# A change to a kernel

A Trainium2 kernel in Tile. Each change is traced through the code before it is run; then its result is given, and at the end why.

## The inputs

From the reference program:

~~~python
D_MODEL = 1024
BATCH = 1
SEQ = 512
DEPTH = 1
DEC_BATCH = 8
DEC_SEQ = 8
PAST_LEN = 1024
PAGE_SIZE = 128
HEAD_DIM = 64
NSA_WIDTH = D_MODEL // 2
GMLP_WIDTH = D_MODEL - NSA_WIDTH
NSA_HEADS = NSA_WIDTH // HEAD_DIM
NSA_KV_HEADS = 2
GQA_GROUP = NSA_HEADS // NSA_KV_HEADS
KV_DIM = NSA_KV_HEADS * HEAD_DIM
N_KV_STREAMS = 4
N_BRANCH = 3
CMP_BLOCK = 32
CMP_STRIDE = 16
CMP_HIDDEN = 128
SLC_BLOCK = 64
N_SELECT = 16
WINDOW = 512
QUERY_BLOCK = 128
FORCE_SCORE = 1e9
GMLP_GROUPS = GMLP_WIDTH // 64
GMLP_GROUP_DIM = GMLP_WIDTH // GMLP_GROUPS
CHUNK = 128
D_FF = 4 * D_MODEL
IN_COLS = NSA_WIDTH + N_KV_STREAMS * KV_DIM + 2 * KV_DIM + N_BRANCH * NSA_HEADS + 2 * GMLP_WIDTH
EPS = 1e-6
kernel_name = 'nsa_gmlp_hybrid_step'
_first_inputs = setup_inputs
_narrow_inputs = setup_inputs
~~~

## The kernel

This version passes the check below. Parts that the changes do not touch are left out, as marked.

~~~python
import itertools
import math
from contextlib import ExitStack
import numpy as np
import concourse.bacc as bacc
import concourse.bass as bass
import concourse.tile as tile
from concourse import mybir
from concourse.bass_utils import run_bass_kernel_spmd
F32 = mybir.dt.float32
F32R = mybir.dt.float32r
BF = mybir.dt.bfloat16
I32 = mybir.dt.int32
AF = mybir.ActivationFunctionType
ALU = mybir.AluOpType
AX = mybir.AxisListType.X
PSUM = bass.MemoryType.PSUM
D = 1024
NP = 512
NT = 576
NEG = -1.0e30
EPS = 1e-6
GC = math.sqrt(2.0 / math.pi)
_CONSTS = {}
def _build_consts():
# ... lines 26 to 28 left out
    def add(name, a):
        a = np.asarray(a, np.float32)
        full = np.zeros((128, a.shape[1]), np.float32)
        full[: a.shape[0]] = a
        blocks.append((name not in kept, name, full))
# ... lines 34 to 63 left out
    for _, name, a in blocks:
        _CONSTS[name] = (o, a.shape[1])
        o += a.shape[1]
    return np.concatenate([b[2] for b in blocks], 1), sum(b[2].shape[1] for b in blocks if not b[0])
CONST_ARRAY, NKEEP = _build_consts()
NCONST = CONST_ARRAY.shape[1]
def bcast(ap, dims):
    return bass.AP(tensor=ap.tensor, offset=ap.offset, ap=[list(ap.ap[0])] + [list(d) for d in dims])
def body(tc, I, O):
    nc = tc.nc
    ctx = ExitStack()
    with ctx:
        _body(ctx, tc, nc, I, O)
def _body(ctx, tc, nc, I, O):
    act, dve, pool, pe, sp = nc.scalar, nc.vector, nc.gpsimd, nc.tensor, nc.sync
    def mm(out, lhsT, rhs, start, stop, first_in_bank=True):
        pe.matmul(out, lhsT, rhs, start=start, stop=stop, skip_group_check=not first_in_bank)
    def cpy(e, out, src, scale=None):
        if e == 'A':
            act.activation(out, src, AF.Copy, **({} if scale is None else dict(scale=scale)))
        elif scale is None:
            (pool if e == 'P' else dve).tensor_copy(out, src)
        else:
            (pool if e == 'P' else dve).tensor_scalar(out, src, scale, None, op0=ALU.mult)
    def split(hi, lo, src, eng=dve):
        act.activation(hi, src, AF.Copy)
        eng.tensor_tensor(lo, src, hi.bitcast(F32), op=ALU.subtract)
    keep = ctx.enter_context(tc.tile_pool(name="keep", bufs=1))
    cst = keep.tile([128, NKEEP], F32, name="cst")
    sp.dma_start(cst, I["consts"][:, :NKEEP])
    cst2_ = []
    def C(name, rows=128):
        o, w = _CONSTS[name]
        return cst[:rows, o:o + w] if o < NKEEP else cst2_[0][:rows, o - NKEEP:o - NKEEP + w]
    ident = C("ident")
    identb = keep.tile([128, 128], BF, name="identb")
    dve.tensor_copy(identb, ident)
    winb = keep.tile([128, 584], BF, name="winb")
    newb = keep.tile([128, 8], BF, name="newb")
    mhalf = keep.tile([128, 1], F32, name="mhalf")
    dve.memset(mhalf, -0.5)
    zero = keep.tile([128, 4], F32, name="zero")
    dve.memset(zero, 0.0)
    OTs = keep.tile([128, 8, 64], F32, name="OTs")
    xin = [I["x_prompt"].rearrange("b s d -> (b s) d")[t * 128:(t + 1) * 128] for t in range(4)]
    xin.append(I["x_sample"].rearrange("b s d -> (b s) d"))
    tsz = [128, 128, 128, 128, 64]
    pools = {}
    def load_unit(pool_, src, n, tag="w", eng=dve):
        raw = pools['wraw'].tile([128, 512], F32, name="raw", tag="raw")
        sp.dma_start(raw[:, :n], src)
        u = pool_.tile([128, 2, 512], F32R, name="wu", tag=tag)
        split(u[:, 0, :n], u[:, 1, :n], raw[:, :n], eng)
        return u
    def rstd_of(pool_, ss, n, rows):
        ms = pool_.tile([128, 1], F32, name="ms", tag="ms")
        dve.tensor_scalar(ms[:rows], ss[:rows], 1.0 / n, EPS, op0=ALU.mult, op1=ALU.add)
        r = pool_.tile([128, 1], F32, name="rstd", tag="rstd")
        pool.tensor_tensor(r[:rows], ms[:rows], mhalf[:rows], op=ALU.pow)
        return r
    def norm_transpose(pool_, ps, tag, x, t, gb, hi, lo, st, first=False):
        rows = tsz[t]
        xn = pool_.tile([128, D], F32, name="xn", tag="xn")
        ss = pool_.tile([128, 1], F32, name="ss", tag="ss")
        hv = [slice(h * 512, h * 512 + 512) for h in range(2)]
        if first:
            s2 = pool_.tile([128, 2], F32, name="ss2", tag="ss2")
            for h in range(2):
                act.activation(xn[:rows, hv[h]], x[:rows, hv[h]], AF.Square, accum_out=s2[:rows, h:h + 1])
            dve.tensor_tensor(ss[:rows], s2[:rows, 0:1], s2[:rows, 1:2], op=ALU.add)
        else:
            act.activation(xn[:rows], x, AF.Square, accum_out=ss[:rows])
        r = rstd_of(pool_, ss, D, rows)
        if not first:
            dve.scalar_tensor_tensor(xn[:rows], x, r[:rows], gb[:rows], op0=ALU.mult, op1=ALU.mult)
        for g in range(2):
            if first:
                dve.scalar_tensor_tensor(xn[:rows, hv[g]], x[:rows, hv[g]], r[:rows], gb[:rows, hv[g]],
                                         op0=ALU.mult, op1=ALU.mult)
            p = ps.tile([128, 4, 128], F32, name="ptr", tag=tag)
            for k in range(4):
                kk = g * 4 + k
                pe.transpose(p[:, k, :rows], xn[:rows, kk * 128:(kk + 1) * 128], ident[:rows, :rows])
            sl = slice(t * 128, t * 128 + rows)
            split(hi[:, g * 4:g * 4 + 4, sl], lo[:, g * 4:g * 4 + 4, sl], p[:, :, :rows])
        if t == 4:
            act.activation(st[:, :, 0:64], hi[:, :, 512:576].bitcast(F32), AF.Copy)
            dve.tensor_copy(st[:, :, 64:128], lo[:, :, 512:576].bitcast(F32))
    def bload(pool_, src, n, name, rows=128):
        g = pool_.tile([rows, n], F32, name=name, bufs=1)
        sp.dma_start(g, bass.AP(tensor=src.tensor, offset=src.offset, ap=[[0, rows], [1, n]]))
        return g
    samp = ctx.enter_context(tc.tile_pool(name="samp", bufs=1, side="right"))
    qzh = samp.tile([128, 4 * 192], F32R, name="qzh")
    qzl = samp.tile([128, 4 * 192], F32R, name="qzl")
    kTn_h = samp.tile([128, 2, 64], F32R, name="kTn_h")
    kTn_l = samp.tile([128, 2, 64], F32R, name="kTn_l")
    gts = samp.tile([128, 4, 3], F32, name="gts")
    w2z = samp.tile([128, 2, 192], F32, name="w2z")
    b2c = samp.tile([128, 2], F32, name="b2c")
    b2r = samp.tile([128, 2, 64], F32, name="b2r")
    b1p = samp.tile([128, 2, 2], F32, name="b1p")
    idx = samp.tile([128, 8], I32, name="idx")
    cot = ctx.enter_context(ExitStack())
    OTp = cot.enter_context(tc.tile_pool(name="otp", bufs=1, side="right")).tile([128, 8, NP], F32, name="OTp")
    cps, cd, cpq, ccs, ckr = (ctx.enter_context(ExitStack()) for _ in range(5))
    pst = cps.enter_context(tc.tile_pool(name="pst", bufs=3, space=PSUM))
    psm = cps.enter_context(tc.tile_pool(name="psm", bufs=5, space=PSUM))
    c3 = cd
    inp = c3.enter_context(tc.tile_pool(name="inp", bufs=1))
    AH = inp.tile([128, 8, NT], F32R, name="AH")
    AL = inp.tile([128, 8, NT], F32R, name="AL")
    AST = inp.tile([128, 8, 128], F32R, name="AST")
    ev = c3.enter_context(tc.tile_pool(name="ev", bufs=1))
    wp = c3.enter_context(tc.tile_pool(name="wp", bufs=4))
    pools['wraw'] = c3.enter_context(tc.tile_pool(name="wraw", bufs=4))
    w_in = I["w_in"][0]
    def tok_step(p, t, k, u, n):
        if t < 4:
            sl = slice(t * 128, (t + 1) * 128)
            mm(p[:, :n], AH[:, k, sl], u[:, 0, :n], k == 0, False)
            mm(p[:, :n], AH[:, k, sl], u[:, 1, :n], False, False)
            mm(p[:, :n], AL[:, k, sl], u[:, 0, :n], False, k == 7)
        else:
            mm(p[:, :n], AST[:, k, :], u[:, 0, :n], k == 0, False)
            mm(p[:, :n], AST[:, k, :], u[:, 1, :n], False, k == 7)
    def tok_mm(c0, n, hook=None, eng=dve):
        ps_ = [psm.tile([128, 512], F32, name="pd", tag="mm") for t in range(5)]
        for k in range(8):
            u = load_unit(wp, w_in[k * 128:(k + 1) * 128, c0:c0 + n], n, eng=eng)
            for t in range(5):
                tok_step(ps_[t], t, k, u, n)
            if hook:
                hook(k)
        return ps_
    def halves(p, n):
        tmp = ev.tile([64, 512], F32, name="htmp", tag="htmp")
        act.activation(tmp[:, :n], p[64:128, :n], AF.Copy)
        return tmp
    pqkv = cpq.enter_context(tc.tile_pool(name="pqkv", bufs=1, side="right", reuse_waits="tile"))
    Ksh = pqkv.tile([128, 2, 32 + NP], F32R, name="Ksh")
    Ksl = pqkv.tile([128, 2, 32 + NP], F32R, name="Ksl")
    Kwh = pqkv.tile([128, 2, NP], F32R, name="Kwh")
    Kwl = pqkv.tile([128, 2, NP], F32R, name="Kwl")
    Vs = pqkv.tile([128, 2, 4, 2, 2, 64], F32R, name="Vs")
    Vc = pqkv.tile([32, 2, 2, 64], F32R, name="Vc")
    gtp = pqkv.tile([128, 4, 24], F32, name="gtp")
    causb = pqkv.tile([128, 128], BF, name="causb")
    cmpb = pqkv.tile([128, 128], BF, name="cmpb")
    kvp_out = O["kvp"].rearrange("l b s c h d -> (l b s) (c h d)")
    winp_out = O["winp"].rearrange("l b s c h d -> (l b s) (c h d)")
    early = ccs.enter_context(tc.tile_pool(name="early", bufs=1, side="right", reuse_waits="tile"))
    cst2 = early.tile([128, NCONST - NKEEP], F32, name="cst2")
    cst2_.append(cst2)
    kraw = ckr.enter_context(tc.tile_pool(name="kraw", bufs=1, side="right", reuse_waits="tile"))
    kv = kraw.tile([128, 4, 512], F32, name="kv")
    wn = kraw.tile([128, 4, 256], F32, name="wn")
    kvs = kraw.tile([64, 512], F32, name="kvs")
    wins = kraw.tile([64, 256], F32, name="wins")
    def ev_kv(t, p):
        if t < 4:
            act.activation(kv[:, t], p, AF.Copy)
            sp.dma_start(kvp_out[t * 128:(t + 1) * 128], kv[:, t])
            vs = kv[:, t, 384:512].rearrange("p (h d) -> p h d", h=2)
            split(Vs[:, 0, t, :, 0, :], Vs[:, 0, t, :, 1, :], vs)
        else:
            tmp = halves(p, 512)
            dve.tensor_tensor(kvs, p[0:64], tmp, op=ALU.add)
            sp.dma_start(O["kvs"].rearrange("l b s c h d -> (l b s) (c h d)"), kvs)
    def ev_win(t, p):
        rows = tsz[t]
        if t < 4:
            act.activation(wn[:, t], p[:, :256], AF.Copy)
            sp.dma_start(winp_out[t * 128:(t + 1) * 128], wn[:, t])
            vs = wn[:, t, 128:256].rearrange("p (h d) -> p h d", h=2)
            split(Vs[:, 1, t, :, 0, :], Vs[:, 1, t, :, 1, :], vs)
            th = ev.tile([128, 24], F32, name="th", tag="th")
            act.activation(th, p[:, 256:280], AF.Tanh, scale=0.5)
            dve.tensor_scalar(gtp[:, t], th, 0.5, 0.5, op0=ALU.mult, op1=ALU.add)
        else:
            tmp = halves(p, 280)
            z = ev.tile([64, 512], F32, name="zs", tag="z")
# ... lines 246 to 248 left out
            for b in range(8):
                pool.dma_start(ws_out[b, 504:512], wins[b * 8:(b + 1) * 8])
            th = ev.tile([64, 24], F32, name="ths", tag="ths")
            act.activation(th, z[:, 256:280], AF.Tanh, scale=0.5)
            gt = ev.tile([64, 24], F32, name="gt", tag="gt")
            dve.tensor_scalar(gt, th, 0.5, 0.5, op0=ALU.mult, op1=ALU.add)
            pg = pst.tile([128, 4, 24], F32, name="pg", tag="tr")
# ... lines 256 to 258 left out
            gm = ev.tile([128, 4, 3, 8], F32, name="gm", tag="gm")
# ... lines 260 to 265 left out
    with ExitStack() as c4:
        wp0 = c4.enter_context(tc.tile_pool(name="wp0", bufs=4, side="right", reuse_waits="tile"))
        n1 = c4.enter_context(tc.tile_pool(name="n1", bufs=2, side="right", reuse_waits="tile"))
        x = []
        us = []
        for t in range(5):
            x.append(n1.tile([128, D], F32, name="x", tag="x", bufs=5))
            w = D // 2 if t == 0 else D
            for c in range(0, D, w):
                sp.dma_start(x[t][:tsz[t], c:c + w], xin[t][:, c:c + w])
            if t == 0:
                g1 = bload(n1, I["ln1_g"], D, "g1")
                norm_transpose(n1, pst, "tr", x[t], t, g1, AH, AL, AST, True)
            for k in (2 * t, 2 * t + 1):
                if k < 8:
                    us.append(load_unit((wp, wp0)[k % 2], w_in[k * 128:(k + 1) * 128, 512:1024], 512))
        for t in range(5):
            if t:
                norm_transpose(n1, pst, "tr", x[t][:tsz[t]], t, g1, AH, AL, AST)
            p = psm.tile([128, 512], F32, name="pd", tag="mm")
            for k in range(8):
                tok_step(p, t, k, us[k], 512)
            ev_kv(t, p)
    sp.dma_start(cst2, I["consts"][:, NKEEP:])
    for dst, name in ((causb, "causal"), (cmpb, "cmpmask"), (winb, "winmask"), (newb, "newmask")):
        pool.tensor_copy(dst, C(name))
    ptt = early.tile([8, 8], I32, name="ptt")
    sp.dma_start(ptt, I["page_table"].rearrange("b g -> g b"), allow_slow_non_contiguous=True)
    ptf = early.tile([8, 8], F32, name="ptf")
    dve.tensor_copy(ptf, ptt)
    pidx = pst.tile([128, 512], F32, name="pidx", tag="tr")
# ... lines 297 to 299 left out
    b1c = early.tile([128, 2], F32, name="b1c")
    posr = early.tile([32, 128], F32, name="posr")
    post = early.tile([128, 2, 2, 8], F32, name="post")
    pool.memset(w2z, 0.0)
    sp.dma_start(posr, I["cmp_pos"][0].rearrange("k (c s) d -> (k c) (s d)", s=2))
    sp.dma_start(w2z[:, :, 64:128], I["cmp_w2"][0].rearrange("k p d -> p k d"))
    sp.dma_start(b1c, I["cmp_b1"][0].rearrange("k p -> p k"), allow_slow_non_contiguous=True)
    for hh in range(2):
        sp.dma_start(b2c[hh * 64:hh * 64 + 64, :], I["cmp_b2"][0].rearrange("k p -> p k"),
                       allow_slow_non_contiguous=True)
    b2 = I["cmp_b2"]
    sp.dma_start(b2r, bass.AP(tensor=b2.tensor, offset=b2.offset, ap=[[0, 128], [64, 2], [1, 64]]))
    ppos = pst.tile([128, 512], F32, name="ppos", tag="tr")
    pe.transpose(ppos[:, :32], posr, ident[:32, :32])
    dve.tensor_copy(post, ppos[:, :32].rearrange("p (k r c) -> p k r c", k=2, r=2))
    w1raw = ckr.enter_context(tc.tile_pool(name="kw1", bufs=1, side="right", reuse_waits="tile")).tile(
        [128, 2, 16, 128], F32, name="w1raw")
    cp = ckr.enter_context(tc.tile_pool(name="cp", bufs=1, side="right", reuse_waits="tile"))
    cpw = ckr.enter_context(tc.tile_pool(name="cpw", bufs=1, side="right", reuse_waits="tile"))
    sp.dma_start(w1raw, I["cmp_w1"][0].rearrange("k (c p) m -> p k c m", p=128))
    def turn_keys(src, col, kh_, kl_, c0):
        p = pst.tile([128, 512], F32, name="pk", tag="tr")
        for t in range(4):
            pe.transpose(p[:, t * 128:(t + 1) * 128], src[:, t, col:col + 128], ident)
        for h in range(2):
            r, o = slice(h * 64, h * 64 + 64), slice(64 - h * 64, 128 - h * 64)
            cs = slice(c0, c0 + 512)
            act.activation(kh_[r, h, cs], p[r], AF.Copy)
            act.activation(kh_[o, h, cs], p[r], AF.Copy)
            for x in (r, o):
                dve.tensor_tensor(kl_[x, h, cs], p[r], kh_[r, h, cs].bitcast(F32), op=ALU.subtract)
    turn_keys(kv, 256, Ksh, Ksl, 32)
    X, pc, gel = [], [], []
    for st in range(2):
        x_ = cp.tile([128, 8, 66], F32, name=f"X{st}")
        p = pst.tile([128, 512], F32, name="pkc", tag="tr")
# ... lines 336 to 343 left out
    def compress_prompt(k):
        st = k // 4
        if k % 4 == 0:
            pc.append(pst.tile([128, 512], F32, name="pc", tag="tr"))
        for c in (2 * (k % 4), 2 * (k % 4) + 1):
            for r in range(2):
                mm(pc[st][:, :65], w1raw[:, st, r * 8 + c, :], X[st][:, c * 66 + r:c * 66 + r + 65],
                   c == 0 and r == 0, c == 7 and r == 1)
        if k % 4 == 3:
            dve.tensor_scalar(b1p[:, st, 0:1], pc[st][:, 64:65], b1c[:, st:st + 1], None, op0=ALU.add)
            dve.tensor_scalar(b1p[:, st, 1:2], b1p[:, st, 0:1], 0.5, None, op0=ALU.mult)
            gel.append(gelu(nc, cpw, pc[st][:, :64], 64, b1p[:, st, 0:1], b1p[:, st, 1:2]))
    vps = tok_mm(1816, 512, compress_prompt)
    pk = pst.tile([128, 512], F32, name="pkc2", tag="tr")
    w2d = cp.tile([128, 128], F32, name="w2d")
# ... lines 359 to 361 left out
    kf = cp.tile([128, 64], F32, name="kf")
    act.activation(kf, pk[:, :64], AF.Identity, bias=b2c[:, 0:1])
    split(Ksh[:, :, 0:32], Ksl[:, :, 0:32], kf.rearrange("p (h n) -> p h n", h=2))
    pvc = pst.tile([128, 512], F32, name="pvc", tag="tr")
    for h in range(2):
        mm(pvc[0:32, h * 64:h * 64 + 64], gel[1][:, h * 32:h * 32 + 32], w2z[:, 1, 64:128], True, True)
    vf = cp.tile([32, 2, 64], F32, name="vf")
# ... lines 369 to 371 left out
    S = c3.enter_context(tc.tile_pool(name="gms", bufs=1)).tile([128, 5, 512], F32, name="S")
    with ExitStack() as c4:
        gm = c4.enter_context(tc.tile_pool(name="gmlp", bufs=1, side="right", reuse_waits="tile"))
        gw = c4.enter_context(tc.tile_pool(name="gw", bufs=2, side="right", reuse_waits="tile"))
        gv = bload(gm, I["ln_v_g"], 512, "gv")
        bv = bload(gm, I["ln_v_b"], 512, "bv")
        wsr = gm.tile([128, 8, 128], F32, name="wsr")
        sp.dma_start(wsr, I["w_s"][0].rearrange("g i j -> i g j"))
        bsc = gm.tile([128, 8], F32, name="bsc")
        sp.dma_start(bsc, I["b_s"][0].rearrange("g i -> i g"), allow_slow_non_contiguous=True)
        bss = gm.tile([64, 8], F32, name="bss")
# ... lines 383 to 386 left out
        wsT = gm.tile([128, 8, 128], F32, name="wsT")
        for g2 in range(2):
            p = pst.tile([128, 4, 128], F32, name="pws", tag="tr")
# ... lines 390 to 392 left out
        prep = pst.tile([64, 8, 8], F32, name="prep", tag="tr")
        mm(prep, C("rep8", 8), wsT[0:8, :, 0:8], True, True)
        rep = gm.tile([64, 8, 8], F32, name="rep")
        dve.tensor_copy(rep, prep)
        BD = gm.tile([64, 8, 64], F32, name="BD")
# ... lines 398 to 400 left out
        for t, p in enumerate(vps):
            rows = tsz[t]
            if t == 4:
                tmp = halves(p, 512)
                p = ev.tile([64, 512], F32, name="zg", tag="z")
                dve.tensor_tensor(p, vps[4][0:64], tmp, op=ALU.add)
            gelu(nc, gw, p, 512, None, None, out=S[:rows, t], rows=rows)
            st6 = gw.tile([128, 6], F32, name="st6", tag="st6")
            dve.bn_stats(st6[:rows], S[:rows, t])
            mv = gw.tile([128, 2], F32, name="mv", tag="mv")
# ... lines 411 to 419 left out
        p = pst.tile([128, 2, 64], F32, name="pkn", tag="tr")
        pe.transpose(p[:, 0, :], kvs[:, 256:384], ident[:64, :64])
        pe.transpose(p[:, 1, :], wins[:, 0:128], ident[:64, :64])
        split(kTn_h, kTn_l, p)
        for g in range(0, 8, 2):
            p = pst.tile([128, 2, 4, 64], F32, name="psg", tag="tr")
# ... lines 426 to 429 left out
        p = pst.tile([64, 8, 64], F32, name="psgs", tag="tr")
# ... lines 431 to 435 left out
    Q = cpq.enter_context(tc.tile_pool(name="pq", bufs=1, side="right", reuse_waits="tile")).tile(
        [128, 8, NP], F32R, name="Q")
    qf = ev.tile([128, 4 * 192], F32, name="qf")
    pool.memset(qf, 0.0)
    qv = qf.rearrange("p (a c) -> p a c", a=4)
    def evac_q(m, half, p):
        c0, c1 = ((0, 288), (288, 512))[half]
        for hp in range(2):
            h = 2 * m + hp
            r = slice(hp * 64, hp * 64 + 64)
            src = p[r, :c1 - c0]
            a, b = slice(hp * 64, hp * 64 + 64), slice(64 - hp * 64, 128 - hp * 64)
            act.activation(Q[a, h, c0:c1], src, AF.Copy, scale=0.125)
            dve.scalar_tensor_tensor(Q[b, h, c0:c1], src, 0.125, Q[a, h, c0:c1].bitcast(F32),
                                     op0=ALU.mult, op1=ALU.subtract)
            if half:
                kh, g = h // 4, h % 4
                src = p[r, 224:288].rearrange("p (a s q) -> p a s q", a=4, s=2)
                for s in range(2):
                    dst = qv[kh * 64:kh * 64 + 64, :, s * 128 + kh * 32 + g * 8: s * 128 + kh * 32 + g * 8 + 8]
                    act.activation(dst, src[:, :, s, :], AF.Copy, scale=0.125)
    def load_pair(c0, i, eng=dve):
        raw = pools['wraw'].tile([128, 2, 256], F32, name="raw", tag="raw")
        sp.dma_start(raw, w_in[i * 256:i * 256 + 256, c0:c0 + 256].rearrange("(a p) c -> p a c", a=2))
        u = wp.tile([128, 2, 2, 256], F32R, name="wu2", tag="w")
        split(u[:, 0], u[:, 1], raw, eng)
        return u
    def q_piece(us, ml, half, p):
        for k in range(8):
            wh, wl = (us[k // 2][:, i, k % 2, ml * 128:(ml + 1) * 128] for i in range(2))
            for j, (w, a) in enumerate(((wh, AH), (wh, AL), (wl, AH))):
                mm(p[:, :288], w, a[:, k, half * 288:half * 288 + 288], k == 0 and j == 0, k == 7 and j == 2)
    us = [load_pair(0, i, pool) for i in range(4)]
    for ml in range(2):
        for half in range(2):
            p = psm.tile([128, 512], F32, name="pq", tag="mm")
            q_piece(us, ml, half, p)
            evac_q(ml, half, p)
    cps.close()
    uw = c3.enter_context(tc.tile_pool(name="uw", bufs=1))
    def beside(ps_):
        us = [load_pair(256, i, pool) for i in range(4)]
        for ml in range(2):
            for half in range(2):
                p = ps_.tile([128, 512], F32, name="pq", tag="fill")
                q_piece(us, ml, half, p)
                evac_q(2 + ml, half, p)
                yield
        act.activation(qzh, qf, AF.Copy)
        dve.tensor_tensor(qzl, qf, qzh.bitcast(F32), op=ALU.subtract)
        prev = None
        def turn(hf, t, u):
            rows = tsz[t]
            p = ps_.tile([128, 2, 128], F32, name="pob", tag="fill")
            for f in range(2):
                pe.transpose(p[:, f, :rows], u[:rows, f * 128:(f + 1) * 128], ident[:rows, :rows])
            dst = (OTp if t < 4 else OTs)[:, 4 + 2 * hf:6 + 2 * hf, (t % 4) * 128:(t % 4) * 128 + rows]
            act.activation(dst, p[:, :, :rows], AF.Copy)
        for hf in range(2):
            us = [load_pair(1304 + hf * 256, i, pool) for i in range(4)]
            for t in range(5):
                rows = tsz[t]
                p = ps_.tile([128, 512], F32, name="pu", tag="fill")
                for k in range(8):
                    uh, ul = (us[k // 2][:, i, k % 2, :] for i in range(2))
                    if t < 4:
                        sl = slice(t * 128, t * 128 + 128)
                        ops = ((AH[:, k, sl], uh), (AH[:, k, sl], ul), (AL[:, k, sl], uh))
                    else:
                        ops = ((AST[:, k], uh), (AST[:, k], ul))
                    for j, (a, w) in enumerate(ops):
                        mm(p[:, :256], a, w, k == 0 and j == 0, k == 7 and j == len(ops) - 1)
                if t == 4:
                    tmp = halves(p, 256)
                    z = ev.tile([64, 512], F32, name="zg", tag="z")[:, :256]
                    dve.tensor_tensor(z, p[0:64, :256], tmp[:, :256], op=ALU.add)
                    p = z
                u = uw.tile([128, 256], F32, name="u", tag="u", bufs=2)
# ... lines 514 to 521 left out
    with ExitStack() as c4:
        def lpool(name, bufs, **kw):
            return c4.enter_context(tc.tile_pool(name=name, bufs=bufs, reuse_waits="tile", **kw))
        def rpool(name, bufs, **kw):
            return cpq.enter_context(tc.tile_pool(name=name, bufs=bufs, reuse_waits="tile", side="right", **kw))
        sw_in = I["state_win_kv"][0].rearrange("b (p s) c h d -> b p s c (h d)", s=4)
        ws_out = O["wins"][0].rearrange("b s c h d -> b s (c h d)")
        def load_window(pr):
            Wk, Wv = [], []
            for c, W in enumerate((Wk, Wv)):
                for sq in range(2):
                    w_ = wn_.tile([128, 4, 128], F32, name="W", tag=f"W{c}{sq}")
                    sp.dma_start(w_, sw_in[2 * pr + sq, :, :, c])
                    W.append(w_)
            for c, W in enumerate((Wk, Wv)):
                for sq in range(2):
                    sp.dma_start(ws_out[2 * pr + sq, 0:504, c * 128:c * 128 + 128].rearrange("(p s) c -> p s c", s=4),
                                 W[sq][2:128])
            return Wk, Wv
# ... lines 541 to 543 left out
        pst = lpool("pst2", 3, space=PSUM)
# ... lines 545 to 547 left out
        G = {}
        def load_pages(pr, gp_, sqs=(0, 1)):
            for sq in sqs:
                b = 2 * pr + sq
                g_ = gp_.tile([128, 8, 512], F32, name="G", tag=f"G{sq}")
                pool.indirect_dma_start(out=g_.rearrange("p s c -> p (s c)"), out_offset=None, in_=cache_rows,
                                        in_offset=bass.IndirectOffsetOnAxis(ap=idx[:, b:b + 1], axis=0))
                G[b] = g_
        def head_scores(B, g):
# ... lines 557 to 559 left out
            s1 = pss.tile([128, 512], F32, name="s1", tag="s")
# ... lines 561 to 563 left out
            else:
                cw, lo = 0, 32
                if g == 0:
                    B["pc3"] = pss.tile([128, 4, 32], F32, name="pc3", tag="s")
# ... lines 568 to 576 left out
            s2 = pss.tile([128, 512], F32, name="s2", tag="s")
# ... lines 578 to 580 left out
            p_ = pa_.tile([128, 32 + (1024 if i > 1 else 512)], F32, name="P", tag=f"P{i // 2}")
# ... lines 582 to 585 left out
            r = sm_.tile([128, 3], F32, name="r", tag="r", bufs=8)
# ... lines 587 to 597 left out
        def values(B):
            kh, i, n, qs, P = B["kh"], B["i"], B["n"], B["qs"], B["P"]
            o = psa.tile([128, 512], F32, name="o", tag="acc")
# ... lines 601 to 603 left out
            for si, (c0, w, v) in enumerate(steps):
                t_ = pst.tile([128, 512], F32, name="tp", tag="tr")
# ... lines 606 to 608 left out
                if si == 0:
                    tf = pt_.tile([128, 512], F32, name="ptf", tag="pth")
# ... lines 611 to 614 left out
                th = pt_.tile([128, 512], F32R, name="pth", tag="pth")
                tl = pt_.tile([128, 512], F32R, name="ptl", tag="ptl")
# ... lines 617 to 620 left out
            tmp = pt_.tile([64, 512], F32, name="otmp", tag="otmp", bufs=1)
# ... lines 622 to 627 left out
        def prompt_attention():
            prev = None
            for kh, i in ((0, 2), (0, 0), (1, 2), (0, 1), (0, 3), (1, 1), (1, 3), (1, 0)):
                B = dict(kh=kh, i=i, n=(i + 1) * 128, qs=slice(i * 128, (i + 1) * 128), P=[],
                         l=sm_.tile([128, 3, 4], F32, name="l", tag="l"), nm=sm_.tile([128, 3, 4], F32, name="nm", tag="nm"))
# ... lines 633 to 648 left out
        for i, _ in enumerate(prompt_attention()):
            if 2 <= i < 18:
                next(fill, None)
            if i == 18:
# ... lines 653 to 655 left out
                gp_ = cs.enter_context(tc.tile_pool(name="gat", bufs=1, reuse_waits="tile"))
                sw = cs.enter_context(tc.tile_pool(name="sw", bufs=1, reuse_waits="tile"))
                wn_ = cs.enter_context(tc.tile_pool(name="wns", bufs=1, reuse_waits="tile"))
                load_pages(0, gp_)
                w1h = sw.tile([128, 2, 16, 128], F32R, name="w1h")
                w1l = sw.tile([128, 2, 16, 128], F32R, name="w1l")
# ... lines 662 to 664 left out
                for st in range(2):
                    for c in range(2):
                        raw = w1r.tile([128, 8, 128], F32, name=f"w1r{st}{c}")
                        sp.dma_start(raw, w1v[:, st, c * 8:c * 8 + 8])
                        raws.append(raw)
                W = load_window(0)
# ... lines 671 to 675 left out
    with cs as c3:
        def lpool(name, bufs, **kw):
            return c3.enter_context(tc.tile_pool(name=name, bufs=bufs, reuse_waits="tile", **kw))
# ... lines 679 to 683 left out
        VB = {}
        new_w = ws_out[:, 504:512, 128:256].rearrange("b q c -> q b c")
        new_s = O["kvs"][0].rearrange("b q c h d -> q b (c h d)")[:, :, 384:512]
        def load_new(pr):
            VB[pr] = pp.tile([80, 2, 128], F32, name="VB", tag="VB", bufs=2)
            sp.dma_start(VB[pr][64:72], new_w[:, 2 * pr:2 * pr + 2])
            sp.dma_start(VB[pr][72:80], new_s[:, 2 * pr:2 * pr + 2])
# ... lines 691 to 697 left out
        pst = lpool("pst3", 1, space=PSUM)
        def vcopy(pr, sq):
            v = xp.tile([128, 8, 128], F32, name="VG", tag=f"VG{sq}")
            dve.tensor_copy(v, G[2 * pr + sq][:, :, 384:512])
            return v
        def hidden(pr, st):
            grs = []
            for h in range(2):
                for sq in range(2):
                    c0 = st * 128 + h * 64
                    gr = xp.tile([128, 8, 64], F32, name="GR", tag="GR", bufs=4)
                    cpy(("DPDP" if st else "APAP" if pr else "AAAD")[h * 2 + sq], gr, G[2 * pr + sq][:, :, c0:c0 + 64])
                    grs.append(gr)
            X = []
            def turn(j):
                t_ = pstA.tile([128, 4, 2, 64], F32, name="tc", tag="tr")
                for a in range(4):
                    pe.transpose(t_[:, a].rearrange("p f n -> p (f n)"),
                                 grs[a][:, 2 * j:2 * j + 2, :].rearrange("p s d -> p (s d)"), ident)
                hl = [xp.tile([128, 2, 258], F32R, name=n, tag=n, bufs=4) for n in ("Xh", "Xl")]
                for x in hl:
                    pool.tensor_copy(x[:, :, 256:258], zero[:, :4].rearrange("p (a b) -> p a b", a=2))
                split(*(x[:, :, :256].rearrange("p f (a n) -> p a f n", a=4) for x in hl), t_)
                X.append(hl)
            pc = psaA.tile([128, 512], F32, name="pcs", tag="acc")
            def product(j):
                Xh, Xl = X[j]
                for f in range(2):
                    for r in range(2):
                        wi = r * 8 + f * 4 + j
                        for i, (w, x) in enumerate(((w1h, Xh), (w1h, Xl), (w1l, Xh))):
                            mm(pc[:, :256], w[:, st, wi, :], x[:, f, r:r + 256], j == 0 and f == 0 and r == 0 and i == 0,
                               j == 3 and f == 1 and r == 1 and i == 2)
# ... lines 731 to 736 left out
        def compress_keys(pr):
            gel = hidden(pr, 0)
            pk = psaA.tile([128, 512], F32, name="pk2", tag="acc")
            mm(pk[:, :128], w2z[:, 0, 64:192], gel[:, 0:128], True, False)
            mm(pk[:, :128], w2z[:, 0, 0:128], gel[:, 128:256], False, True)
            kcf = ga_.tile([128, 256], F32, name="kcf", tag="gxh256")[:, :128]
            act.activation(kcf, pk[:, :128], AF.Identity, bias=b2c[:, 0:1])
            kcv = kcf.rearrange("p (s n) -> p s n", s=2)
            KWh = kp.tile([128, 2, 584], F32R, name="KWh", tag="KWh")
            KWl = kp.tile([128, 2, 584], F32R, name="KWl", tag="KWl")
            split(KWh[:, :, 0:64], KWl[:, :, 0:64], kcv)
            return KWh, KWl
        def compress_values(pr):
            gel = hidden(pr, 1)
            pv = psaA.tile([64, 2, 2, 64], F32, name="pv2", tag="acc")
            for sq in range(2):
                for h in range(2):
                    f = sq == 0 and h == 0
                    mm(pv[:, sq, h, :], gel[:, (h * 2 + sq) * 64:(h * 2 + sq) * 64 + 64], w2z[:, 1, 64:128],
                       f, True, f)
            dve.tensor_tensor(VB[pr][0:64].rearrange("p s (h d) -> p (s h) d", h=2),
                              pv.rearrange("p s h d -> p (s h) d"), bcast(b2r[0:64, 1], [[0, 4], [1, 64]]), op=ALU.add)
        def build_keys(pr, Wk, KWh, KWl):
            KSh = kp.tile([128, 2, 1032], F32R, name="KSh", tag="KSh")
            KSl = kp.tile([128, 2, 1032], F32R, name="KSl", tag="KSl")
            for sq in range(2):
                for g2 in range(2):
                    t_ = pstA.tile([128, 4, 128], F32, name="ts_", tag="tr")
# ... lines 765 to 768 left out
                t_ = pstA.tile([128, 4, 128], F32, name="tw_", tag="tr")
# ... lines 770 to 776 left out
        def soft(pr, keys):
            KSh, KSl, KWh, KWl = keys
            def scores(ps_, Kh, Kl, c0, c1, last):
                n = c1 - c0
                for sq in range(2):
                    qs = slice(pr * 192 + sq * 64, pr * 192 + sq * 64 + 128)
                    mm(ps_[:, :n], qzh[:, qs], Kh[:, sq, c0:c1], sq == 0, False)
                    mm(ps_[:, :n], qzh[:, qs], Kl[:, sq, c0:c1], False, False)
                    mm(ps_[:, :n], qzl[:, qs], Kh[:, sq, c0:c1], False, last and sq == 1)
            w_a = pss.tile([128, 512], F32, name="w_a", tag="s")
            scores(w_a, KWh, KWl, 0, 292, False)
            mm(w_a[:, :292], identb, winb[:, 0:292], False, True)
            w_b = pss.tile([128, 512], F32, name="w_b", tag="s")
            scores(w_b, KWh, KWl, 292, 584, False)
            mm(w_b[:, :292], identb, winb[:, 292:584], False, True)
            P = pp.tile([128, 80 + 1024 + 512], F32, name="P2", tag="P2")
            nm = s2_.tile([128, 10], F32, name="nm2", tag="nm2")
            l = s2_.tile([128, 8], F32, name="l2", tag="l2")
            dve.tensor_reduce(nm[:, 0:1], w_a[:, 0:64], axis=AX, op=ALU.max, negate=True)
            act.activation(P[:, 0:64], w_a[:, 0:64], AF.Exp, bias=nm[:, 0:1], accum_out=l[:, 0:1])
            rc = s2_.tile([128, 1], F32, name="rc", tag="rc")
# ... lines 798 to 800 left out
            pg = psm.tile([128, 512], F32, name="pgs", tag="mm")
            mm(pg[:, :64], C("gsum"), P[:, 0:64], True, True)
            pn = s2_.tile([128, 16, 4], F32, name="pn", tag="pn")
            dve.tensor_copy(pn, pg[:, :64].rearrange("p (a b) -> p a b", b=4))
            act.activation(P[:, 0:64], P[:, 0:64], AF.Copy, scale=gts[:, pr, 0:1])
            imp = s2_.tile([128, 14], F32, name="imp", tag="imp")
            e1 = s2_.tile([128, 14], F32, name="e1", tag="e1")
# ... lines 808 to 810 left out
            mn = s2_.tile([128, 2], F32, name="mn", tag="mn")
# ... lines 812 to 814 left out
            drop = s2_.tile([128, 16], F32, name="drop", tag="drop")
# ... lines 816 to 822 left out
            S = P[:, 72:1104]
            dap = bcast(drop, [[0, 6], [1, 16], [0, 4]])
            for ci, (c0, c1) in enumerate(((0, 384), (384, 768), (768, 1032))):
                s_ = pss.tile([128, 512], F32, name="s_", tag="s")
# ... lines 827 to 838 left out
            r = s2_.tile([128, 2], F32, name="r2", tag="r2")
# ... lines 840 to 845 left out
        def values(pr, P, Wv, VG):
            PTs = [pp.tile([80, 128], F32, name="PTn", tag="PTn")]
            for q4 in range(4):
                t_ = pst.tile([128, 4, 128], F32, name="tp2", tag="tr")
# ... lines 850 to 856 left out
                PTs.append(pp.tile([128, 4, 128], F32, name="PT", tag="PT", bufs=2))
                cpy("D" if q4 == 3 else "A", PTs[q4], t_)
            o = psm.tile([128, 2, 64], F32, name="o2", tag="mm")
            def value(sq, i):
                qs = slice(sq * 64, sq * 64 + 64)
                if i == 12:
                    mm(o[:, sq], VB[pr][0:80, sq, :], PTs[0][:, qs], sq == 0, False, sq == 0)
                else:
                    v = VG[sq][:, i] if i < 8 else Wv[sq][:, i - 8, :]
                    mm(o[:, sq], v, PTs[1 + i // 4][:, i % 4, qs], False, i == 11, sq == 0)
# ... lines 867 to 879 left out
        for pr in range(4):
            P = soft(pr, keys)
            VG = [vcopy(pr, sq) for sq in range(2)]
# ... lines 883 to 888 left out
            if pr < 3:
                W = load_window(pr + 1)
# ... lines 891 to 893 left out
    def tpool(name, bufs, **kw):
        return ctx.enter_context(tc.tile_pool(name=name, bufs=bufs, reuse_waits="tile", **kw))
    Hh = tpool("foh", 1).tile([128, 8, NT], F32R, name="Hh")
    pools['wraw'] = tpool("wraw2", 7)
    fwa = tpool("fwa", 3)
    Hl = tpool("fol", 1).tile([128, 8, NT], F32R, name="Hl")
    evp = tpool("evp", 2)
    fwb = tpool("fwb", 5)
    fw = [fwa] * 3 + [fwb] * 5
# ... lines 903 to 906 left out
    Hst = fb.tile([128, 8, 128], F32R, name="Hst")
    R = [None] * 4 + [fb.tile([64, D], F32, name="R4")]
    psds = [tpool(f"psd{i}", n, space=PSUM) for i, n in enumerate((3, 2, 1))]
    banks = itertools.cycle(psds[:1] * 3 + psds[1:2] * 2 + psds[2:])
    def bank():
        return next(banks).tile([128, 512], F32, name="acc", tag="mm")
    ps2 = tpool("ps2", 2, space=PSUM)
    w_out = I["w_out"][0]
    def acc(t, p, c0, evp):
        if t < 4:
            dve.tensor_tensor(R[t][:, c0:c0 + 512], p, R[t][:, c0:c0 + 512], op=ALU.add)
        else:
            tmp = evp.tile([64, 512], F32, name="atmp", tag="atmp")
            act.activation(tmp, p[64:128], AF.Copy)
            tm2 = evp.tile([64, 512], F32, name="atm2", tag="atm2")
            dve.tensor_tensor(tm2, p[0:64], tmp, op=ALU.add)
            pool.tensor_tensor(R[4][:, c0:c0 + 512], tm2, R[4][:, c0:c0 + 512], op=ALU.add)
    def out_units(nh, fw):
        return [load_unit(fw[k], w_out[k * 128:(k + 1) * 128, nh * 512:nh * 512 + 512], 512) for k in range(8)]
    def out_proj(t, nh, us):
        p = bank()
        for k in range(8):
            if t < 4:
                sl = slice(t * 128, (t + 1) * 128)
                mm(p, Hh[:, k, sl], us[k][:, 0], k == 0, False)
                mm(p, Hh[:, k, sl], us[k][:, 1], False, False)
                mm(p, Hl[:, k, sl], us[k][:, 0], False, k == 7)
            else:
                mm(p, Hst[:, k], us[k][:, 0], k == 0, False)
                mm(p, Hst[:, k], us[k][:, 1], False, k == 7)
        acc(t, p, nh * 512, evp)
    us = [out_units(0, fw)]
    for k in (4, 5, 6, 7, 0, 1, 2, 3):
        split(Hh[:, k, 0:512], Hl[:, k, 0:512], OTp[:, k], pool)
    us.append(out_units(1, fw2))
    split(Hst[:, :, 0:64], Hst[:, :, 64:128], OTs)
    cot.close()
    rpl = ctx.enter_context(tc.tile_pool(name="res", bufs=1, side="right", reuse_waits="tile"))
    for t in range(5):
        if t < 4:
            R[t] = rpl.tile([128, D], F32, name=f"R{t}")
        sp.dma_start(R[t], xin[t])
    with ExitStack() as c3:
        n2 = c3.enter_context(tc.tile_pool(name="n2b", bufs=2, reuse_waits="tile"))
        g2 = bload(n2, I["ln2_g"], D, "g2")
        done = set()
        for t, nh in ((0, 0), (1, 0), (2, 0), (3, 0), (0, 1), (1, 1), (2, 1), (3, 1), (4, 0), (4, 1)):
            out_proj(t, nh, us[nh])
            done.add((t, nh))
            if (t, 1 - nh) in done:
                norm_transpose(n2, ps2, "tr", R[t], t, g2, Hh, Hl, Hst)
    fp = ctx.enter_context(tc.tile_pool(name="fp", bufs=1))
    rp = ctx.enter_context(tc.tile_pool(name="rp", bufs=2))
    gf = bload(fp, I["ln_f_g"], D, "gf")
    KC = 4
    yo = [O["yp"].rearrange("b s d -> (b s) d")[t * 128:(t + 1) * 128] for t in range(4)]
    yo.append(O["ys"].rearrange("b s d -> (b s) d"))
    def last_norm(t, final):
        rows = tsz[t]
        if final:
            y = [rp.tile([128, 512], F32, name="yh", tag=f"yh{h}", bufs=1) for h in range(2)]
            q = rp.tile([128, 512], F32, name="yq", tag="yq", bufs=1)
            s2 = rp.tile([128, 2], F32, name="ss2", tag="ss2", bufs=1)
            ss = rp.tile([128, 1], F32, name="ssf", tag="ssf")
            for h in range(2):
                x = R[t][:, h * 512:h * 512 + 512]
                act.activation(q[:rows], x, AF.Square, accum_out=s2[:rows, h:h + 1])
                (dve if h else pool).tensor_tensor(y[h][:rows], x, gf[:rows, h * 512:h * 512 + 512], op=ALU.mult)
            dve.tensor_tensor(ss[:rows], s2[:rows, 0:1], s2[:rows, 1:2], op=ALU.add)
            r = rstd_of(rp, ss, D, rows)
            act.activation(y[0][:rows], y[0][:rows], AF.Copy, scale=r[:rows])
            dve.tensor_scalar(y[1][:rows], y[1][:rows], r[:rows], None, op0=ALU.mult)
            for h in range(2):
                sp.dma_start(yo[t][:, h * 512:h * 512 + 512], y[h][:rows])
            return
        ss = rp.tile([128, 1], F32, name="ssf", tag="ssf")
        y = rp.tile([128, D], F32, name="y", tag="y")
        act.activation(y[:rows], R[t], AF.Square, accum_out=ss[:rows])
        r = rstd_of(rp, ss, D, rows)
        dve.scalar_tensor_tensor(y[:rows], R[t], r[:rows], gf[:rows], op0=ALU.mult, op1=ALU.mult)
        sp.dma_start(yo[t], y[:rows])
    w_ff1, w_ff2 = I["w_ff1"][0], I["w_ff2"][0]
    for c in range(32 // KC):
        us = [load_unit(fw[k], w_ff1[k * 128:(k + 1) * 128, c * 512:c * 512 + 512], 512) for k in range(8)]
        Fh = fp.tile([128, KC, NT], F32R, name="Fh", tag="Fh")
        Fl = fp.tile([128, KC, NT], F32R, name="Fl", tag="Fl")
        Fst = fp.tile([128, KC, 128], F32R, name="Fst", tag="Fst")
        def up(m, c0, p):
            for k in range(8):
                wh = us[k][:, 0, m * 128:(m + 1) * 128]
                wl = us[k][:, 1, m * 128:(m + 1) * 128]
                for j, (w, a) in enumerate(((wh, Hh), (wh, Hl), (wl, Hh))):
                    mm(p[:, :288], w, a[:, k, c0:c0 + 288], k == 0 and j == 0, k == 7 and j == 2)
        def square(m, pab):
            r = rp.tile([128, NT], F32, name="relu", tag="relu")
            f2 = rp.tile([128, NT], F32, name="f2", tag="f2")
            for i, p in enumerate(pab):
                act.activation(r[:, i * 288:i * 288 + 288], p[:, :288], AF.Relu)
            dve.tensor_tensor(f2, r, r, op=ALU.mult)
            split(Fh[:, m], Fl[:, m], f2)
            pool.tensor_copy(Fst[:, m, 0:64], Fh[:, m, 512:576].bitcast(F32))
            pool.tensor_copy(Fst[:, m, 64:128], Fl[:, m, 512:576].bitcast(F32))
        for m0 in range(0, KC, 2):
            pab = [[bank() for i in range(2)] for _ in range(2)]
# ... lines 1011 to 1015 left out
        def down(t, nh, vs):
            p = bank()
            for m in range(KC):
                if t < 4:
                    sl = slice(t * 128, (t + 1) * 128)
                    mm(p, Fh[:, m, sl], vs[m][:, 0], m == 0, False)
                    mm(p, Fh[:, m, sl], vs[m][:, 1], False, False)
                    mm(p, Fl[:, m, sl], vs[m][:, 0], False, m == KC - 1)
                else:
                    mm(p, Fst[:, m], vs[m][:, 0], m == 0, False)
                    mm(p, Fst[:, m], vs[m][:, 1], False, m == KC - 1)
            acc(t, p, nh * 512, evp)
        def down_units(nh):
            return [load_unit(fw2[nh * KC + m], w_ff2[(c * KC + m) * 128:(c * KC + m + 1) * 128, nh * 512:nh * 512 + 512], 512)
                    for m in range(KC)]
        if c < 32 // KC - 1:
# ... lines 1032 to 1041 left out
def gelu(nc, pool_, src, n, bias, hbias, out=None, rows=128, times=None):
    sq = pool_.tile([128, n], F32, name="gsq", tag=f"gsq{n}")
    xh = pool_.tile([128, n], F32, name="gxh", tag=f"gxh{n}")
# ... lines 1045 to 1047 left out
        nc.scalar.activation(xh, src, AF.Copy, scale=0.5)
    else:
        nc.scalar.activation(sq, src, AF.Square, bias=bias)
        nc.scalar.activation(xh, src, AF.Identity, bias=hbias, scale=0.5)
# ... lines 1052 to 1055 left out
    nc.scalar.activation(sq, sq, AF.Tanh, scale=GC)
    if isinstance(out, str):
        out = sq
    if out is None:
        out = pool_.tile([128, n], F32, name="gout", tag=f"gout{n}", bufs=2)
# ... lines 1061 to 1063 left out
_INS = ["x_prompt", "x_sample", "cache_kv", "state_win_kv", "page_table", "ln1_g", "w_in", "cmp_w1", "cmp_b1",
        "cmp_w2", "cmp_b2", "cmp_pos", "ln_v_g", "ln_v_b", "w_s", "b_s", "w_out", "ln2_g", "w_ff1", "w_ff2", "ln_f_g"]
_OUTS = [("yp", (1, 512, 1024)), ("ys", (8, 8, 1024)), ("kvp", (1, 1, 512, 4, 2, 64)), ("kvs", (1, 8, 8, 4, 2, 64)),
         ("winp", (1, 1, 512, 2, 2, 64)), ("wins", (1, 8, 512, 2, 2, 64)), ("vs", (1, 8, 8, 512))]
def kernel(**inputs):
    nc = bacc.Bacc("TRN2", target_bir_lowering=False, num_devices=1)
    arrays, I, O = {}, {}, {}
    for name in _INS:
        a = np.ascontiguousarray(inputs[name])
        arrays[f"in_{name}"] = a
        I[name] = nc.dram_tensor(f"in_{name}", a.shape, mybir.dt.from_np(a.dtype), kind="ExternalInput").ap()
    arrays["in_consts"] = CONST_ARRAY
    I["consts"] = nc.dram_tensor("in_consts", CONST_ARRAY.shape, F32, kind="ExternalInput").ap()
    for name, shape in _OUTS:
        O[name] = nc.dram_tensor(f"out_{name}", shape, F32, kind="ExternalOutput").ap()
# ... lines 1079 to 1083 left out
~~~

## The check

Each version is built for the chip and then run in the instruction-level simulator with its race detector on. The run must end, and the outputs must be finite and agree with the reference within bounds. A version can fail by a data race, a semaphore race, a deadlock, NaN or inf, wrong values, a read of memory that it has not written, or a refusal by the build. The simulator fills memory that was never written with NaN and refuses most reads of bytes that still belong to an earlier tile. Tile gives a tile its slot at its first write; tiles of one tag take their slots in the order in which the code first writes them, while other ready work may be reordered; a deadlock over slots is found when the kernel is built.

## Change 1, to the kernel above

~~~diff
--- before.py
+++ after.py
@@ -85,9 +85,13 @@
             (pool if e == 'P' else dve).tensor_copy(out, src)
         else:
             (pool if e == 'P' else dve).tensor_scalar(out, src, scale, None, op0=ALU.mult)
-    def split(hi, lo, src, eng=dve):
-        act.activation(hi, src, AF.Copy)
-        eng.tensor_tensor(lo, src, hi.bitcast(F32), op=ALU.subtract)
+    def split(hi, lo, src, eng=dve, scale=None):
+        if scale is None:
+            act.activation(hi, src, AF.Copy)
+            eng.tensor_tensor(lo, src, hi.bitcast(F32), op=ALU.subtract)
+        else:
+            act.activation(hi, src, AF.Copy, scale=scale)
+            eng.scalar_tensor_tensor(lo, src, scale, hi.bitcast(F32), op0=ALU.mult, op1=ALU.subtract)
     keep = ctx.enter_context(tc.tile_pool(name="keep", bufs=1))
     cst = keep.tile([128, NKEEP], F32, name="cst")
     sp.dma_start(cst, I["consts"][:, :NKEEP])
@@ -109,11 +113,12 @@
     xin.append(I["x_sample"].rearrange("b s d -> (b s) d"))
     tsz = [128, 128, 128, 128, 64]
     pools = {}
-    def load_unit(pool_, src, n, tag="w", eng=dve):
+    gcol = keep.tile([128, 16], F32, name="gcol")
+    def load_unit(pool_, src, n, tag="w", eng=dve, g=None):
         raw = pools['wraw'].tile([128, 512], F32, name="raw", tag="raw")
         sp.dma_start(raw[:, :n], src)
         u = pool_.tile([128, 2, 512], F32R, name="wu", tag=tag)
-        split(u[:, 0, :n], u[:, 1, :n], raw[:, :n], eng)
+        split(u[:, 0, :n], u[:, 1, :n], raw[:, :n], eng, None if g is None else gcol[:, g:g + 1])
         return u
     def rstd_of(pool_, ss, n, rows):
         ms = pool_.tile([128, 1], F32, name="ms", tag="ms")
@@ -121,7 +126,7 @@
         r = pool_.tile([128, 1], F32, name="rstd", tag="rstd")
         pool.tensor_tensor(r[:rows], ms[:rows], mhalf[:rows], op=ALU.pow)
         return r
-    def norm_transpose(pool_, ps, tag, x, t, gb, hi, lo, st, first=False):
+    def norm_transpose(pool_, ps, tag, x, t, hi, lo, st, first=False):
         rows = tsz[t]
         xn = pool_.tile([128, D], F32, name="xn", tag="xn")
         ss = pool_.tile([128, 1], F32, name="ss", tag="ss")
@@ -134,12 +139,8 @@
         else:
             act.activation(xn[:rows], x, AF.Square, accum_out=ss[:rows])
         r = rstd_of(pool_, ss, D, rows)
-        if not first:
-            dve.scalar_tensor_tensor(xn[:rows], x, r[:rows], gb[:rows], op0=ALU.mult, op1=ALU.mult)
         for g in range(2):
-            if first:
-                dve.scalar_tensor_tensor(xn[:rows, hv[g]], x[:rows, hv[g]], r[:rows], gb[:rows, hv[g]],
-                                         op0=ALU.mult, op1=ALU.mult)
+            dve.tensor_scalar(xn[:rows, hv[g]], x[:rows, hv[g]], r[:rows], None, op0=ALU.mult)
             p = ps.tile([128, 4, 128], F32, name="ptr", tag=tag)
             for k in range(4):
                 kk = g * 4 + k
@@ -190,7 +191,7 @@
     def tok_mm(c0, n, hook=None, eng=dve):
         ps_ = [psm.tile([128, 512], F32, name="pd", tag="mm") for t in range(5)]
         for k in range(8):
-            u = load_unit(wp, w_in[k * 128:(k + 1) * 128, c0:c0 + n], n, eng=eng)
+            u = load_unit(wp, w_in[k * 128:(k + 1) * 128, c0:c0 + n], n, eng=eng, g=k)
             for t in range(5):
                 tok_step(ps_[t], t, k, u, n)
             if hook:
@@ -266,22 +267,32 @@
     with ExitStack() as c4:
         wp0 = c4.enter_context(tc.tile_pool(name="wp0", bufs=4, side="right", reuse_waits="tile"))
         n1 = c4.enter_context(tc.tile_pool(name="n1", bufs=2, side="right", reuse_waits="tile"))
-        x = []
+        x = [n1.tile([128, D], F32, name="x", tag="x", bufs=5) for t in range(5)]
         us = []
-        for t in range(5):
-            x.append(n1.tile([128, D], F32, name="x", tag="x", bufs=5))
-            w = D // 2 if t == 0 else D
+        def load_x(t, w=D):
             for c in range(0, D, w):
                 sp.dma_start(x[t][:tsz[t], c:c + w], xin[t][:, c:c + w])
-            if t == 0:
-                g1 = bload(n1, I["ln1_g"], D, "g1")
-                norm_transpose(n1, pst, "tr", x[t], t, g1, AH, AL, AST, True)
-            for k in (2 * t, 2 * t + 1):
-                if k < 8:
-                    us.append(load_unit((wp, wp0)[k % 2], w_in[k * 128:(k + 1) * 128, 512:1024], 512))
+        def load_w(ks):
+            for k in ks:
+                us.append(load_unit((wp, wp0)[k % 2], w_in[k * 128:(k + 1) * 128, 512:1024], 512, g=k))
+        load_x(0, D // 2)
+        grow = n1.tile([16, 128], F32, name="grow", bufs=1)
+        for i, name in enumerate(("ln1_g", "ln2_g")):
+            sp.dma_start(grow[i * 8:i * 8 + 8], I[name].rearrange("l (k p) -> (l k) p", p=128))
+        pg_ = pst.tile([128, 512], F32, name="pgc", tag="tr")
+        pe.transpose(pg_[:, :16], grow, ident[:16, :16])
+        dve.tensor_copy(gcol, pg_[:, :16])
+        norm_transpose(n1, pst, "tr", x[0], 0, AH, AL, AST, True)
+        load_w((0, 1))
+        load_x(1)
+        load_w((2, 3, 4, 5))
+        load_x(2)
+        load_w((6, 7))
+        load_x(3)
+        load_x(4)
         for t in range(5):
             if t:
-                norm_transpose(n1, pst, "tr", x[t][:tsz[t]], t, g1, AH, AL, AST)
+                norm_transpose(n1, pst, "tr", x[t][:tsz[t]], t, AH, AL, AST)
             p = psm.tile([128, 512], F32, name="pd", tag="mm")
             for k in range(8):
                 tok_step(p, t, k, us[k], 512)
@@ -458,7 +469,8 @@
         raw = pools['wraw'].tile([128, 2, 256], F32, name="raw", tag="raw")
         sp.dma_start(raw, w_in[i * 256:i * 256 + 256, c0:c0 + 256].rearrange("(a p) c -> p a c", a=2))
         u = wp.tile([128, 2, 2, 256], F32R, name="wu2", tag="w")
-        split(u[:, 0], u[:, 1], raw, eng)
+        for a in range(2):
+            split(u[:, 0, a], u[:, 1, a], raw[:, a], eng, gcol[:, 2 * i + a:2 * i + a + 1])
         return u
     def q_piece(us, ml, half, p):
         for k in range(8):
@@ -948,13 +960,12 @@
         sp.dma_start(R[t], xin[t])
     with ExitStack() as c3:
         n2 = c3.enter_context(tc.tile_pool(name="n2b", bufs=2, reuse_waits="tile"))
-        g2 = bload(n2, I["ln2_g"], D, "g2")
         done = set()
         for t, nh in ((0, 0), (1, 0), (2, 0), (3, 0), (0, 1), (1, 1), (2, 1), (3, 1), (4, 0), (4, 1)):
             out_proj(t, nh, us[nh])
             done.add((t, nh))
             if (t, 1 - nh) in done:
-                norm_transpose(n2, ps2, "tr", R[t], t, g2, Hh, Hl, Hst)
+                norm_transpose(n2, ps2, "tr", R[t], t, Hh, Hl, Hst)
     fp = ctx.enter_context(tc.tile_pool(name="fp", bufs=1))
     rp = ctx.enter_context(tc.tile_pool(name="rp", bufs=2))
     gf = bload(fp, I["ln_f_g"], D, "gf")
@@ -987,7 +998,7 @@
         sp.dma_start(yo[t], y[:rows])
     w_ff1, w_ff2 = I["w_ff1"][0], I["w_ff2"][0]
     for c in range(32 // KC):
-        us = [load_unit(fw[k], w_ff1[k * 128:(k + 1) * 128, c * 512:c * 512 + 512], 512) for k in range(8)]
+        us = [load_unit(fw[k], w_ff1[k * 128:(k + 1) * 128, c * 512:c * 512 + 512], 512, g=8 + k) for k in range(8)]
         Fh = fp.tile([128, KC, NT], F32R, name="Fh", tag="Fh")
         Fl = fp.tile([128, KC, NT], F32R, name="Fl", tag="Fl")
         Fst = fp.tile([128, KC, 128], F32R, name="Fst", tag="Fst")
~~~

### Trace

1. The diff, hunk by hunk.
 - `split` gains `scale`; the scaled branch uses an ACT Copy with `scale` plus `scalar_tensor_tensor` on `eng`.
 - New `gcol` [128,16] F32 in `keep` (64 B per partition); `load_unit` gains `g`, selecting `gcol[:, g:g + 1]`.
 - `norm_transpose` loses `gb`; both paths now use one `tensor_scalar` per half of `xn`.
 - `tok_mm` passes `g=k`.
 - The opening block takes all five `x` tiles from a list and reorders the loads. `g1` goes; `grow` [16,128], a PSUM tile `pg_` of tag "tr", a transpose and a copy into `gcol` come in.
 - `load_pair` splits per `a` with column `2*i+a`.
 - `g2` and its load go; the second norm call loses its argument.
 - The `w_ff1` loads pass `g=8 + k`.

2. `split` scaled. `act.activation(hi, src, AF.Copy, scale=scale)` has a [128,1] SBUF operand. The Trainium skill's ScalarE page gives scale as an immediate or a per-partition pointer, applied as one fused multiply-add, and `cpy`-like code already uses `scale=gts[:, pr, 0:1]` with Copy. The low part is `(src*scale) - hi`, with operands `op0=mult, op1=subtract`, in that order. Is hi + lo equal to src*scale? With a zero bias the ACT product is rounded once in fp32, then to the F32R output. The other engine forms the product in fp32 and subtracts that hi. The sum is the product to fp32 level, as good as the old split of raw weights. Output F32R from such an instruction is already present in `evac_q` on VectorE.

3. Is the same instruction legal on GpSimd? `load_pair(0, i, pool)` and `load_pair(256, i, pool)` make `eng` GpSimd, so `pool.scalar_tensor_tensor` runs with `raw[:, a]`, pointer `gcol[:, c:c+1]` and `u[:, 0, a].bitcast(F32)`. All operands are SBUF, so the ban on PSUM is respected. Each has 128 partitions from 0, each Q7 core on its own 16, and every producer is on another engine (SP DMA, ACT, DVE) under Tile's semaphores. The printed code has GpSimd running `tensor_tensor`, `tensor_copy` and, in `cpy`, `tensor_scalar`, but never this form. The Trainium skill does not say that GpSimd rejects or accepts it. This stays the one open point about the build.

4. `gcol` contents. `grow[i * 8:i * 8 + 8]` takes `I[name].rearrange("l (k p) -> (l k) p", p=128)`: for i=0, row k of 0..7 is ln1_g[k*128 .. k*128+127]; for i=1, rows 8..15 are ln2_g. All 16 rows are written before the transpose reads them. The pattern needs a leading axis of size 1: `w_in`, `cmp_pos` and `w_s` all carry it through `[0]`, while the gain's own shape is not printed; `ln2_g` and `ln1_g` being per layer with `DEPTH = 1` fits. `pe.transpose(pg_[:, :16], grow, ident[:16, :16])` gives out [128,16] with out[p,j] = grow[j,p]. So gcol[p,k] = ln1_g[k*128+p] and gcol[p,8+k] = ln2_g[k*128+p].

5. Column indices. `load_w((0, 1))` loads rows k*128.. with g=k: k=0 column 0; a middle k=5 column 5 against rows 640..767; last k=7 column 7 against rows 896..1023. `load_pair` i=0 has a=0,1 at columns 0,1; i=3 has columns 6,7 and rows 768+a*128+p, which is k=6,7. `q_piece` reads `us[k // 2][:, i, k % 2, ...]`, the same k. FFN k=7 gives column 15, the last of 16. No index overruns.

6. Does every consumer of the unscaled activations meet a scaled weight? `AH`, `AL`, `AST` are read in `tok_step`, `q_piece` and the u loop of `beside`. `tok_step` gets units from `load_w` or `tok_mm`, both scaled. `q_piece` and `beside` get units from `load_pair`, always scaled. After `norm_transpose`, `Hh` and `Hl` are read in `up`, whose `us` carries `g=8 + k`. The earlier use of `Hh` in `out_proj` holds attention output with `w_out` unscaled through `out_units`, and `w_ff2` in `down_units` is unscaled too. The gain is applied exactly once on each path. The final norm keeps its own `gf`.

7. `norm_transpose` reads and writes. For first, x is `x[0]` with `x[:rows, hv[g]]`, both halves loaded by `load_x(0, D // 2)`. For t=1..4, x is `x[t][:tsz[t]]`; at t=4 it has 64 rows and `x[:64, hv[g]]` stays inside. `R[4]` is [64, D], also inside. `xn` is written by ACT Square, then by DVE in halves, and half g is transposed after its own write: k=0..3 with g=0 reads columns 0..511, g=1 reads 512..1023. Nothing reads a half not yet rescaled. The WAW between ACT and DVE on `xn` is a tracked dependency, as is `r` from GpSimd.

8. Removed waits. Dropping `g1` and `g2` removes the waits of the DVE op on those DMAs, which protected only the gain bytes. The new readers of `gcol` are ACT and DVE or GpSimd; both depend on `dve.tensor_copy(gcol, pg_[:, :16])`, which precedes every `load_unit` with g in program order. DVE reading its own DVE-written `gcol` as a pointer scalar is the stale-read case that the VectorE page warns of without a semaphore; Tile records it as a RAW on the tile and emits that wait.

9. Slots and a possible cycle. `x` has `bufs=5` and five tiles, so no x load waits. `wp` and `wp0` have 4 each, and k even/odd takes 4 and 4. `wraw` has 4: raws 0..3 are free, raw 4 waits for the split of unit 0, raw 7 for that of unit 3. In the code the order of the SP loads is x0 (two halves), grow twice, raw 0, 1, x1, raw 2, 3, 4, 5, x2, raw 6, 7, x3, x4. Could raw 4 wait on something behind it on SP? The split of unit 0 needs raw 0, `gcol` (grow, both DMAs earlier) and, on ACT, the work of norm 0, which needs only x0, `cst` and `mhalf`. All are ahead. x2 behind raw 5 is needed only by norm 2, after `ev_kv(1)`, whose products need units 0..7; those do not need x2. No loop of waits forms.

10. PSUM. `pg_` is [128,512] F32, 2 KiB, one of three "tr" slots. It is freed after the copy into `gcol`; norm 0 then takes two. 3 + 5 = 8 banks, unchanged. The transpose writes columns 0..15 and the copy reads only those.

11. Names. `x` and `us` are read by `load_x` and `load_w` at call time, before `us` is rebound for `load_pair`. In `turn_keys`, `x` is that function's own local. `load_unit`'s closure finds `gcol`, defined just above it. `grow` and `pg_` clash with nothing printed.

12. Space. `n1` loses 4096 B (`g1`) and gains 512 B; `n2b` loses 4096 B. `keep` gains 64 B for the whole run. The total at the attention peak cannot be formed, as several pools are left out; 64 B is small growth.

13. Neighbours. `load_pair` now issues two ACT Copies and two GpSimd ops per pair, each half tied to its own `u[:, :, a]`. Together they write all of `u`, a in 0,1 and 256 columns each, so no byte stays NaN before `q_piece` reads `us[3][:, 1, 1, ...]`.

14. Weighing. The values follow the algebra (x·r)·(g·W), with every path scaled once. The riskiest new access is the read of `gcol` by the splits, closed by `dve.tensor_copy(gcol, pg_[:, :16])` standing before `load_w((0, 1))`. What remains is a build refusal, from GpSimd's `scalar_tensor_tensor` or 64 B of space; neither is shown by a printed line. The forecast is that it passes.

Verdict before the run: it passes the check (chance of passing: 80 in 100).

### Result

The version was refused by the build.

~~~text
ValueError: I-904: Engine Pool is invalid for TensorScalarPtr instruction. Must be DVE. A scalar_tensor_tensor runs only on the Vector engine (DVE), and the compiler refuses the program. Use nc.vector.scalar_tensor_tensor
  line 428, in _body: for t, p in enumerate(tok_mm(1024, 280, eng=pool)):
  line 194, in tok_mm: u = load_unit(wp, w_in[k * 128:(k + 1) * 128, c0:c0 + n], n, eng=eng, g=k)
  line 121, in load_unit: split(u[:, 0, :n], u[:, 1, :n], raw[:, :n], eng, None if g is None else gcol[:, g:g + 1])
  line 94, in split: eng.scalar_tensor_tensor(lo, src, scale, hi.bitcast(F32), op0=ALU.mult, op1=ALU.subtract)
~~~

## Trying a fix

The message refuses `scalar_tensor_tensor` on Pool; only DVE may run it. Step 3 of the trace left this open. `tok_mm(1024, 280, eng=pool)` at line 428 reaches `load_unit` with `g=k` at line 194, so line 121 passes a `gcol` column and `split` takes its new scaled branch, whose line 94 issues the op on `eng`. Before the change the same call issued `tensor_tensor`, which Pool runs. `load_pair(0, i, pool)` and `load_pair(256, i, pool)` would hit the same line later. The repair can supply `src * scale - hi` on DVE for every scaled unit. Fixing the engine inside that branch covers all callers, needs no temporary tile, and leaves unscaled splits, such as that of `OTp`, on Pool.

~~~diff
--- before.py
+++ after.py
@@ -92,5 +92,5 @@
         else:
             act.activation(hi, src, AF.Copy, scale=scale)
-            eng.scalar_tensor_tensor(lo, src, scale, hi.bitcast(F32), op0=ALU.mult, op1=ALU.subtract)
+            dve.scalar_tensor_tensor(lo, src, scale, hi.bitcast(F32), op0=ALU.mult, op1=ALU.subtract)
     keep = ctx.enter_context(tc.tile_pool(name="keep", bufs=1))
     cst = keep.tile([128, NKEEP], F32, name="cst")
~~~

No scaled split can now issue the refused form on Pool, and `evac_q` already runs it on DVE with an F32R output. No tile or byte is added. The splits of the 280-column units and of `load_pair` move into the DVE queue, where they wait only for `raw`, `gcol` and the ACT copy, so no cycle is expected. The 64 bytes of `gcol` at a later space peak, in left-out pools, remain the main risk. Chance of passing: 86 in 100.

The patched version passed the check.

The run confirms that moving the scaled subtraction to DVE cures the refusal, with the gain folding kept; the patched version was not run on a chip. It gives up Pool as the engine for scaled low parts: `eng` is now ignored there. The space risk rested on left-out pools, and it did not materialise.

## Why change 1 failed

The deciding rule comes from the build's message: a `scalar_tensor_tensor` belongs to the Vector engine alone. Before the change, `split` issued only `tensor_tensor` on `eng`, so a caller's choice of `pool` was harmless. The change made the instruction depend on `scale` while the engine stayed the caller's choice, and nothing kept the two apart.

On a chip. The build refuses this version, so no program exists and nothing reaches a chip.

The trace in hindsight. Step 3 found the line and the engine, noted that the printed code has GpSimd "running `tensor_tensor`, `tensor_copy` and, in `cpy`, `tensor_scalar`, but never this form", and left the point open. Step 14 then let an unsettled legality question stand inside a forecast of 80.

The printed kernel gave a strong hint. Every unchanged `scalar_tensor_tensor` shown is `dve.scalar_tensor_tensor`, as in `evac_q` and `last_norm`. An instruction form new to its engine deserved to lower the forecast further.

Step 3 named two of the `load_pair` calls as Pool users and left out `load_pair(1304 + hf * 256, i, pool)`. `tok_mm` forwards its own `eng` to `load_unit`, beside the changed `g=k`; step 1 noted its `g=k` and step 6 that its units are scaled, but neither followed `eng` along the path that the message names. The call `tok_mm(1024, 280, eng=pool)` stands in left-out lines, so only the message shows it; the three printed `load_pair` callers pass Pool to the same instruction. Step 13 rested on the same open point: it counted "two GpSimd ops per pair" as issued, and the build allows neither of them.

The patched version passed with `gcol` still in `keep`, so the 64 B of space that step 14 also held open was no obstacle.

To carry over. When a helper takes the engine as a parameter and a change swaps the instruction it issues, list every caller that passes a different engine, forwarded defaults included, and check the new instruction on each. In this case `scalar_tensor_tensor` was legal only on the Vector engine, while the `tensor_tensor` that it replaced also built on Pool.
